# A change to a kernel

A Trainium2 kernel in Tile for eight cores. Each change is traced through the code before it is run; then its result is given, and at the end why.

## The inputs

From the reference program:

~~~python
D_MODEL = 1024
BATCH = 1
SEQ = 512
DEPTH = 2
N_META = 16
BLOCK_Q = 128
MIX_WIDTH = D_MODEL // 2
V_HEAD_DIM = 64
MLA_HEADS = MIX_WIDTH // V_HEAD_DIM
QK_NOPE_DIM = 64
QK_ROPE_DIM = 32
QK_HEAD_DIM = QK_NOPE_DIM + QK_ROPE_DIM
Q_LORA_RANK = 3 * D_MODEL // 8
KV_LORA_RANK = D_MODEL // 4
ROPE_BASE = 10000.0
CONV_WIDTH = MIX_WIDTH
CONV_K = 3
S5_WIDTH = MIX_WIDTH
S5_GROUP = 16
S5_GROUPS = S5_WIDTH // S5_GROUP
S5_STATE = 64
N_BRANCH = 3
D_FF = 128 * ((8 * D_MODEL // 3 + 127) // 128)
ALPHA = (2.0 * DEPTH) ** 0.25
BETA = (8.0 * DEPTH) ** -0.25
LN_EPS = 1e-5
RMS_EPS = 1e-6
IN_SPLITS = (Q_LORA_RANK, KV_LORA_RANK, QK_ROPE_DIM, CONV_WIDTH, CONV_WIDTH, CONV_WIDTH, S5_WIDTH, N_BRANCH * D_MODEL)
D_IN = sum(IN_SPLITS)
kernel_name = "hybrid_mla_shortconv_s5_deepnorm_macaron"
~~~

The reference program's inputs, by name, type and shape, before any split over the cores:

~~~text
x: bfloat16 [1, 512, 1024]
meta: bfloat16 [16, 1024]
ffn1_w_gate: bfloat16 [2, 1024, 2816]
ffn1_w_up: bfloat16 [2, 1024, 2816]
ffn1_w_down: bfloat16 [2, 2816, 1024]
ln1_g: bfloat16 [2, 1024]
ln1_b: bfloat16 [2, 1024]
w_in: bfloat16 [2, 1024, 5792]
mla_q_norm_g: bfloat16 [2, 384]
mla_w_uq: bfloat16 [2, 384, 768]
mla_kv_norm_g: bfloat16 [2, 256]
mla_w_ukv: bfloat16 [2, 256, 1024]
mla_w_o: bfloat16 [2, 512, 1024]
conv_w: bfloat16 [2, 3, 512]
conv_b: bfloat16 [2, 512]
conv_w_out: bfloat16 [2, 512, 1024]
s5_a_re: bfloat16 [2, 32, 64]
s5_a_im: bfloat16 [2, 32, 64]
s5_log_dt: bfloat16 [2, 32]
s5_b_re: bfloat16 [2, 32, 64, 16]
s5_b_im: bfloat16 [2, 32, 64, 16]
s5_c_re: bfloat16 [2, 32, 16, 64]
s5_c_im: bfloat16 [2, 32, 16, 64]
s5_d: bfloat16 [2, 32, 16]
s5_w_glu: bfloat16 [2, 512, 512]
s5_b_glu: bfloat16 [2, 512]
s5_w_out: bfloat16 [2, 512, 1024]
w_o: bfloat16 [2, 1024, 1024]
ln2_g: bfloat16 [2, 1024]
ln2_b: bfloat16 [2, 1024]
ffn2_w_gate: bfloat16 [2, 1024, 2816]
ffn2_w_up: bfloat16 [2, 1024, 2816]
ffn2_w_down: bfloat16 [2, 2816, 1024]
ln3_g: bfloat16 [2, 1024]
ln3_b: bfloat16 [2, 1024]
~~~

## The kernel

This version passes the check below. Parts that the changes do not touch are left out, as marked.

~~~python
import math
import numpy as np
import ml_dtypes
from concourse import mybir
import concourse.bass as bass
G = [list(range(8))]
ACT = mybir.ActivationFunctionType
OP = mybir.AluOpType
BF = mybir.dt.bfloat16
F32 = mybir.dt.float32
I32 = mybir.dt.int32
T, H, S, NT, F = 528, 264, 8, 33, 8
QB = 88
ALPHA = math.sqrt(2.0)
PI = math.pi
TURN = 6.283185
RC = 0.375 * 0.375
MAGIC = 1.5 * 2.0 ** 23
def input_shard_spec():
    a = ("core_a", "core_b", "hbm")
    col = (None, None, a)
    row = (None, a, None)
    return {
        "ffn1_w_gate": col, "ffn1_w_up": col, "ffn1_w_down": row,
        "ffn2_w_gate": col, "ffn2_w_up": col, "ffn2_w_down": row,
        "mla_w_uq": col, "mla_q_norm_g": (None, a), "mla_kv_norm_g": (None, a), "mla_w_ukv": col, "mla_w_o": col,
        "conv_w": (None, None, a), "conv_b": (None, a), "conv_w_out": col,
        "s5_a_re": row, "s5_a_im": row, "s5_log_dt": (None, a),
        "s5_b_re": (None, a, None, None), "s5_b_im": (None, a, None, None),
        "s5_c_re": (None, a, None, None), "s5_c_im": (None, a, None, None),
        "s5_d": row, "s5_w_glu": col, "s5_b_glu": (None, a), "s5_w_out": col,
        "w_o": row,
    }
def _consts():
    pos = np.arange(T, dtype=np.float32)
    inv = (10000.0 ** (-np.arange(0, 32, 2, dtype=np.float32) / 32)).astype(np.float32)
    ang = inv[:, None] * pos[None, :]
    cos, sin = np.cos(ang), np.sin(ang)
    tq = np.ones((128, T), np.float32)
# ... lines 40 to 42 left out
    for o in (64, 96):
        for i in range(32):
            dup[i, o + i] = 1.0
        for i in range(16):
            dup[32 + 16 + i, o + i] = -1.0
            dup[32 + i, o + 16 + i] = 1.0
    ident = np.eye(128, dtype=np.float32)
    mask = np.zeros((128, QB), np.float32)
    for q in range(QB):
# ... lines 52 to 57 left out
    selr[1::16, 1] = 1.0
    cst = np.concatenate([sel, mask, selr], axis=1)
    b = ml_dtypes.bfloat16
    return ident.astype(b), cst.astype(b), np.concatenate([tq, dup, ident], axis=1)
def kernel(tc, ins, outs):
    nc = tc.nc
    V, A, P, PE, SP = nc.vector, nc.scalar, nc.gpsimd, nc.tensor, nc.sync
    from contextlib import ExitStack
    es = ExitStack()
    with es:
        cp = es.enter_context(tc.sbuf_pool(name="cp", bufs=1))
# ... lines 69 to 74 left out
        def pair():
            return pp.tile([128, 2, 512], F32, name="pair", tag="pair")
        def single(shape=(128, 512), dt=F32):
            return ps1.tile(list(shape), dt, name="single", tag="single")
        k_id, k_cst, k_f32 = _consts()
        ident = cp.tile([128, 128], BF, name="ident")[:]
        SP.dma_start(out=ident, in_=nc.inline_tensor(k_id, name="kident")[:, :])
        cst = cp.tile([128, 128 + QB + 2], BF, name="cst")
        sel, mask, selr = cst[:, 0:128], cst[:, 128:128 + QB], cst[:, 128 + QB:130 + QB]
        tqd = cp.tile([128, T + 256], F32, name="tqd")
        tq, dup, identf = tqd[:, 0:T], tqd[:, T:T + 128], tqd[:, T + 128:T + 256]
        m8 = [cp.tile([128, 8, H], BF, name="m8%d" % h) for h in range(2)]
        xg = [[cp.tile([128, 8, H], BF, name="xg%d%d" % (h, i)) for i in range(2)] for h in range(2)]
        rv = [cp.tile([128, 8, H], BF, name="rv%d" % h) for h in range(2)]
        cg = [cp.tile([128, 6, H], BF, name="cg%d" % h) for h in range(2)]
        eb = [cp.tile([128, 16, H], BF, name="eb%d" % h) for h in range(2)]
# ... lines 91 to 96 left out
        cc = es.enter_context(tc.collective(
            replica_groups=G, sems=44,
            shared_outs=flat([xg[0], xg[1], rv, cg, eb])))
        nsem = [0]
        def nxt():
            nsem[0] += 1
            return cc.sems[nsem[0] - 1]
        def reduce_scatter(h, i):
            s = nxt()
            inc = cc.remote_dma_broadcast_einops(rv[h][:], m8[h][:], remote_sem=s,
                                                 rearrange="R p S f -> S p R f")
            cc.wait_inc(s, inc, acquire=[rv[h][:]])
        def gather(dst, src, pat, **sizes):
            s = nxt()
            inc = cc.remote_dma_broadcast_einops(dst, src, remote_sem=s, repeat=pat, sizes=sizes or None)
            cc.wait_inc(s, inc, acquire=[dst])
        def tmp2(tag):
            t = sp.tile([128, 2, 2, H], BF, name="t" + tag, tag=tag, bufs=1)
            return t[:].rearrange("p a b t -> p (a b t)")
        def tmp3(tag):
            t = sp.tile([128, 3, H], F32, name="t" + tag, tag=tag, bufs=1)
            return t[:].rearrange("p a t -> p (a t)").bitcast(BF)[:, 0:1024]
        def tmp4(tag):
            t = sp.tile([128, 3, H], F32, name="t" + tag, tag=tag, bufs=1)
            return t[:, 0:2].rearrange("p a t -> p (a t)")
        blocks = [(0, 16, None), (16, 128, 0), (144, 120, 128),
                  (264, 128, 248), (392, 128, 376), (520, 8, 504)]
        mv = [m[:].rearrange("p s f -> p (s f)") for m in m8]
# ... lines 125 to 127 left out
        def load_block(i):
            t0, n, r = blocks[i]
            src = ins["meta"][:, :] if r is None else ins["x"][0, r:r + n, :]
            SP.dma_start(out=xr[i][0:n, :], in_=src)
        for i in (1, 0, 2):
# ... lines 133 to 135 left out
        W = [dict(), dict()]
        gates = cp.tile([1, 64], BF, name="gates")
        hist = []
        def paced(out, in_):
            if len(hist) > 1:
                n = len(hist)
                SP.dma_start(out=gates[0:1, n % 64:n % 64 + 1], in_=hist[-2])
            SP.dma_start(out=out, in_=in_)
            v = out[0:1] if len(out.shape) == 2 else out[0:1, 0]
            hist.append(v[0:1, 0:1])
        def load_ffn_paced(l, nm):
            alloc_ffn(l, nm)
            wg, wu, wd = W[l][nm]
            for t, n in ((wg, "_w_gate"), (wu, "_w_up")):
                src = ins[nm + n][l].rearrange("(k p) c -> p k c", p=128)
                for k in range(0, 8, 4):
                    paced(t[:, k:k + 4], src[:, k:k + 4])
            d = ins[nm + "_w_down"][l]
            for k in range(2):
                paced(wd[:, k], d[128 * k:128 * k + 128])
            paced(wd[0:96, 2], d[256:352])
        def alloc_ffn(l, nm):
            wg = ffp.tile([128, 8, 352], BF, name="wg", tag="wg")
            wu = ffp.tile([128, 8, 352], BF, name="wu", tag="wu")
            wd = ffp.tile([128, 3, 1024], BF, name="wd", tag="wd")
            W[l][nm] = (wg, wu, wd)
        def load_gate(l, nm):
            alloc_ffn(l, nm)
            SP.dma_start(out=W[l][nm][0][:], in_=ins[nm + "_w_gate"][l].rearrange("(k p) c -> p k c", p=128))
        def load_up(l, nm):
            SP.dma_start(out=W[l][nm][1][:], in_=ins[nm + "_w_up"][l].rearrange("(k p) c -> p k c", p=128))
        def load_ffn(l, nm):
            load_gate(l, nm)
            load_up(l, nm)
        def load_down(l, nm):
            wd = W[l][nm][2]
            d = ins[nm + "_w_down"][l]
            SP.dma_start(out=wd[:, 0:2, :], in_=d[0:256].rearrange("(k p) c -> p k c", p=128))
            SP.dma_start(out=wd[0:96, 2, :], in_=d[256:352])
        def load_win(l):
            w = wp.tile([128, 8, 768], BF, name="win", tag="win")
# ... lines 177 to 188 left out
        def prep_mix(l):
            uq = W[l]["uq"]
            P.tensor_scalar(uq[:, :, 96:112], uq[:, :, 80:96], -1.0, 0.0, OP.mult, OP.add)
            P.tensor_copy(uq[:, :, 112:128], uq[:, :, 64:80])
        def load_mix(l):
            d = W[l]
            uq = wp.tile([128, 3, 128], BF, name="uq", tag="uq")
            wkv = wp.tile([128, 2, 128], BF, name="wkv", tag="wkv")
            wout = wp.tile([128, 3, 4, 128], BF, name="wout", tag="wout")
            glu = wp.tile([128, 4, 128], BF, name="glu", tag="glu")
            wo = wp.tile([128, 1024], BF, name="wo", tag="wo")
            def rows(dst, name, k):
                src = ins[name][l].rearrange("(r k j) c -> k r j c", r=8, k=k)
                for i in range(k):
                    SP.dma_start(out=dst[:, i], in_=src[i])
            rows(uq[:, :, 0:96], "mla_w_uq", 3)
            rows(wkv[:], "mla_w_ukv", 2)
            P.memset(glu[:, :, 0:64], 0.0)
            rows(glu[:, :, 64:128], "s5_w_glu", 4)
            for i, nm in enumerate(("mla_w_o", "conv_w_out", "s5_w_out")):
                rows(wout[:, i], nm, 4)
            SP.dma_start(out=wo[:], in_=ins["w_o"][l])
            d["uq"], d["wkv"] = uq, wkv
            d["out"], d["glu"], d["wo"] = wout, glu, wo
        lnraw = cp.tile([96, 128], BF, name="lnraw")
        prm = cp.tile([128, 3, 4], BF, name="prm")
        braw = cp.tile([128, 2, 4, 16], BF, name="braw")
        craw = cp.tile([128, 2, 2, 64], BF, name="craw")
        sm = cp.tile([128, 2, 8], BF, name="sm")
# ... lines 218 to 225 left out
        load_down(0, "ffn1")
        SP.dma_start(out=braw[:, 0], in_=ins["s5_b_re"].rearrange("l (t g) n h -> (g n) l t h", g=2))
        SP.dma_start(out=braw[:, 1], in_=ins["s5_b_im"].rearrange("l (t g) n h -> (g n) l t h", g=2))
        for i in range(3, 6):
            load_block(i)
        for c, nm in enumerate(("s5_c_re", "s5_c_im")):
            SP.dma_start(out=craw[64:128, :, c, :], in_=ins[nm].rearrange("l g h n -> (g h) l n"))
        for i, nm in enumerate(("ln1_g", "ln1_b", "ln2_g", "ln2_b", "ln3_g", "ln3_b")):
            SP.dma_start(out=lnraw[16 * i:16 * i + 16, :], in_=ins[nm].rearrange("l (f p) -> (l f) p", p=128))
        cw = cp.tile([64, 6], BF, name="cw")
# ... lines 236 to 245 left out
        load_ffn_paced(0, "ffn2")
        idn = [ident[0:b[1], 0:b[1]] for b in blocks[:5]] + [ident[32:40, 32:40]]
        def transpose_block(i):
            t0, n, r = blocks[i]
            h, t0 = divmod(t0, H)
            ps = single((128, 8, 128), BF)
            for f in range(8):
                PE.transpose(ps[:, f, 0:n], xr[i][0:n, f * 128:f * 128 + 128], idn[i])
            (V.tensor_copy if i % 2 else A.copy)(xg[h][1][:, :, t0:t0 + n], ps[:, :, 0:n])
        for i in (1, 0, 2):
            transpose_block(i)
        xown = [None, None]
        def own0(h):
            xo = xp.tile([128, 8, NT], F32, name="xr%d" % h, tag="xr%d" % h)
            V.tensor_copy(xo[:], xg[h][1][:, :, bass.ds(pidv * NT, NT)])
            xown[h] = xo
        half_pi = cp.tile([128, 1], F32, name="half_pi")
        P.memset(half_pi[:], 1.5707963)
        ones = cp.tile([128, 128], BF, name="ones")
        P.memset(ones[:], 1.0 / 1024)
        lnp = cp.tile([128, 6, 2, 8], BF, name="lnp")
        lnE = cp.tile([128, 6, 2, 8, NT], BF, name="lnE")
        def prep_ln():
            ps = single((128, 1024), BF)
            PE.transpose(ps[:, 0:96], lnraw[:, :], ident[0:96, 0:96])
            V.tensor_copy(lnp[:].rearrange("p a l f -> p (a l f)"), ps[:, 0:96])
            for a in range(6):
                V.tensor_copy(lnE[:, a].rearrange("p l f t -> p (l f) t"),
                              lnp[:, a].rearrange("p l f -> p (l f)").unsqueeze(2).broadcast_to([128, 16, NT]))
        smf = cp.tile([128, 2, 8], F32, name="smf")
        tabC = cp.tile([128, 4, T], BF, name="tabC")
        tabS = cp.tile([128, 4, T], BF, name="tabS")
        mag = cp.tile([128, 4], F32, name="mag")
        BT = cp.tile([128, 8, 128], BF, name="BT")
        CT = cp.tile([128, 8, 128], BF, name="CT")
        CTn = cp.tile([128, 4, 128], BF, name="CTn")
        Dm = cp.tile([128, 2, 128], BF, name="Dm")
        bgl = cp.tile([128, 2], F32, name="bgl")
        th = cp.tile([128, 4], F32, name="th")
        posi, pos = tmp2("z1").bitcast(I32), tmp2("z0").bitcast(F32)
        def phase_args(E, sn, cs, an, pos, i):
            E.tensor_scalar(sn, pos, th[:, i:i + 1], 0.0, OP.mult, OP.add)
            yield
            E.tensor_scalar(an, sn, MAGIC, -MAGIC, OP.add, OP.add)
            yield
            E.tensor_sub(sn, sn, an)
            yield
            if E is V:
                V.scalar_tensor_tensor(cs, sn, -1.0, sn, OP.mult, OP.max)
            else:
                E.tensor_scalar(an, sn, 0.0, 2.0, OP.max, OP.mult)
                yield
                E.tensor_sub(cs, an, sn)
            yield
        args = [tmp2(tag).bitcast(F32) for tag in ("pr", "qr", "bs")]
        m8v = m8[0][:].rearrange("p s f -> p (s f)").rearrange("p (j t) -> p j t", j=2)
        def anv(t):
            return t[:, 2:4].rearrange("p a t -> p (a t)").bitcast(F32)
        def phases0():
            args.append(tmp2("z1").bitcast(F32))
            for i in range(2):
                yield from phase_args(V, args[2 * i + 1], args[2 * i], anv(tabC), pos, i)
        def phases1():
            P.iota(posi, pattern=[[1, T]], base=0, channel_multiplier=0)
            P.tensor_copy(pos, posi)
            yield
            args1.extend(tmp4(g) for g in ("gt0", "gt1"))
            args1.extend(m8v[:, j].bitcast(F32) for j in range(2))
            for i in range(2):
                yield from phase_args(P, args1[2 * i + 1], args1[2 * i], anv(tabS), pos, 2 + i)
        args1 = []
        def tables(l, ars):
            for j in (0, 1, 3, 2):
                ar = ars[j]
                A.activation((tabC, tabS)[j % 2][:, 2 * l + j // 2, :], ar, ACT.Sin,
                             scale=(-TURN, TURN)[j % 2], bias=(half_pi[:], 0.0)[j % 2])
        def transpose8(src, dst):
            ps = single((128, 8, 128), BF)
            sv = src.rearrange("p l t c x -> p (l t c) x")
            for i in range(8):
                PE.transpose(ps[:, i, :], sv[:, i, :], ident)
            V.tensor_copy(dst[:], ps[:])
        def prep_small():
            P.tensor_copy(smf[:], sm[:])
            P.tensor_copy(smf[0:64, :, 0:3], cw[:].rearrange("p (l k) -> p l k", l=2))
            P.tensor_scalar(bgl[:], smf[:, :, 4], 0.5, 0.0, OP.mult, OP.add)
            for l in range(2):
                P.tensor_scalar(Dm[:, l], ident, smf[:, l, 5:6], 0.0, OP.mult, OP.add)
        def prep_s5():
            pf = cp.tile([128, 3, 4], F32, name="pf")
            V.tensor_copy(pf[:], prm[:])
            are, aim = pf[:, 0, :], pf[:, 1, :]
            def t4(nm):
                return cp.tile([128, 4], F32, name=nm)
            dt, dm = t4("dt"), t4("dm")
            A.activation(dt[:], pf[:, 2, :], ACT.Exp)
            V.tensor_mul(th[:], dt[:], aim)
            V.tensor_mul(dm[:], dt[:], are)
            A.activation(mag[:], dm[:], ACT.Exp)
            yield
            nn = cp.tile([128, 2, 4], F32, name="nn")
            V.tensor_scalar(th[:], th[:], 1 / (2 * PI), None, OP.mult)
            V.tensor_scalar(nn[:, 0], th[:], MAGIC, -MAGIC, OP.add, OP.add)
            V.tensor_sub(th[:], th[:], nn[:, 0])
            sc = cp.tile([128, 2, 4], F32, name="sc")
            V.tensor_scalar(sc[:, 0], th[:], 0.25, None, OP.add)
            V.tensor_copy(sc[:, 1], th[:])
            V.tensor_scalar(nn[:], sc[:], MAGIC, -MAGIC, OP.add, OP.add)
            V.tensor_sub(sc[:], sc[:], nn[:])
            yield
            A.activation(sc[:], sc[:], ACT.Sin, scale=TURN)
            tables(0, args)
            tables(1, args1)
            rvv = rv[0][:].rearrange("p s f -> p (s f)")
            X = rvv[:, 0:1024].rearrange("p (l t c x) -> p l t c x", l=2, t=2, c=2)
            Y = rvv[:, 1024:2048].rearrange("p (l t c x) -> p l t c x", l=2, t=2, c=2)
            P.memset(X, 0.0)
            P.memset(Y, 0.0)
            yield
            nr, ni, den, t1, t2 = t4("nr"), t4("ni"), t4("den"), t4("t1"), t4("t2")
            cr, ci = t4("cr"), t4("ci")
            V.tensor_mul(nr[:], mag[:], sc[:, 0])
            V.tensor_scalar(nr[:], nr[:], -1.0, None, OP.add)
            V.tensor_mul(ni[:], mag[:], sc[:, 1])
            V.tensor_mul(den[:], are, are)
            V.tensor_mul(t1[:], aim, aim)
            V.tensor_add(den[:], den[:], t1[:])
            V.reciprocal(den[:], den[:])
            V.tensor_mul(t1[:], nr[:], are)
            V.tensor_mul(t2[:], ni[:], aim)
            V.tensor_add(t1[:], t1[:], t2[:])
            V.tensor_mul(cr[:], t1[:], den[:])
            V.tensor_mul(t1[:], ni[:], are)
            V.tensor_mul(t2[:], nr[:], aim)
            V.tensor_sub(t1[:], t1[:], t2[:])
            V.tensor_mul(ci[:], t1[:], den[:])
            yield
            b1 = cp.tile([128, 4, 16], F32, name="b1")
            b2 = cp.tile([128, 4, 16], F32, name="b2")
            bb = cp.tile([128, 2, 2, 2, 16], F32, name="bb")
            crb = cr[:].unsqueeze(2).broadcast_to([128, 4, 16])
            cib = ci[:].unsqueeze(2).broadcast_to([128, 4, 16])
            V.tensor_mul(b1[:], braw[:, 0], crb)
            V.tensor_mul(b2[:], braw[:, 1], cib)
            V.tensor_sub(bb[:, 0].rearrange("p l t h -> p (l t) h"), b1[:], b2[:])
            V.tensor_mul(b1[:], braw[:, 1], crb)
            V.tensor_mul(b2[:], braw[:, 0], cib)
            V.tensor_add(bb[:, 1].rearrange("p l t h -> p (l t) h"), b1[:], b2[:])
            for c in range(2):
                for t in range(2):
                    for g in range(2):
                        o = 64 + (2 * t + g) * 16
                        V.tensor_copy(X[g * 64:g * 64 + 64, :, t, c, o:o + 16],
                                      bb[g * 64:g * 64 + 64, c, :, t, :])
            yield
            transpose8(X, BT)
            yield
            mk = cp.tile([128, 4], F32, name="mk")
            V.reduce_sum(mk[64:128, :], ident[64:128, 64:128].rearrange("p (a b) -> p a b", a=4),
                         axis=mybir.AxisListType.X)
            for t in range(2):
                for g in range(2):
                    for c in range(2):
                        V.tensor_scalar(Y[64:128, :, t, c, g * 64:g * 64 + 64], craw[64:128, :, c],
                                        mk[64:128, 2 * t + g:2 * t + g + 1], 1.0 - 2.0 * c, OP.mult, OP.mult)
            transpose8(Y, CT)
            V.tensor_scalar(CTn[:], CT[:].rearrange("p (i c) x -> p i c x", c=2)[:, :, 0], -1.0, None, OP.mult)
        own0(0)
        class X0:
            def __init__(self, h):
                self.h = h
            def rhs(self, f):
                return xg[self.h][1][:, f]
            def out(self, ap):
                return ap
        class XG:
            def __init__(self, t):
                self.t = t
            def rhs(self, f):
                return self.t[:, :, f * NT:f * NT + NT]
            def out(self, ap):
                return ap.rearrange("p (s t) -> p s t", s=8)
        xcur = [X0(0), X0(1)]
        xlow = [None, None]
        def evac_rows(h, mm, scale, on_dve=False):
            for j in range(4):
                ps = pair()
                for i in range(2):
                    mm(2 * j + i, ps[:, i, 0:H])
                o = m8[h][:].rearrange("p s (f t) -> p f s t", f=8)[:, 2 * j:2 * j + 2]
                src = ps[:, :, 0:H].rearrange("p f (s t) -> p f s t", s=8)
                if on_dve:
                    for i in range(2):
                        V.tensor_scalar(o[:, i], src[:, i], scale, None, OP.mult)
                else:
                    A.activation(o, src, ACT.Copy, scale=scale)
                yield
        def ffn(l, nm, h, ri, on_dve=False):
            wg, wu, wd = W[l][nm]
            x = xcur[h]
            hs = sp.tile([128, 3, H], BF, name="hs", tag="hs")
            for m in range(3):
                n = 128 if m < 2 else 96
                pg, pu = single(), single()
                t = sp.tile([128, H], F32, name="ft", tag="ft")
                for ps, w in ((pg, wg), (pu, wu)):
                    for f in range(8):
                        PE.matmul(x.out(ps[0:n, 0:H]), w[:, f, m * 128:m * 128 + n], x.rhs(f),
                                  start=f == 0, stop=f == 7)
                    if ps is pg:
                        A.activation(t[0:n], ps[0:n, 0:H], ACT.Tanh, scale=0.5)
                        yield
                V.scalar_tensor_tensor(t[0:n], t[0:n], 1.0, pg[0:n, 0:H], OP.add, OP.mult)
                yield
                V.tensor_mul(hs[0:n, m], t[0:n], pu[0:n, 0:H])
                yield
            def mm(f, out):
                for k in range(3):
                    n = 128 if k < 2 else 96
                    PE.matmul(out, wd[0:n, k, f * 128:f * 128 + 128], hs[0:n, k],
                              start=k == 0, stop=k == 2)
            yield from evac_rows(h, mm, 0.25, on_dve)
            reduce_scatter(h, ri)
        def rsqrt(v, n, p, tag, fill=None):
            yi = sp.tile([128, n], I32, name="rq" + tag, tag="rq" + tag)
            y = yi[0:p].bitcast(F32)
            t = sp.tile([128, n], F32, name="rt" + tag, tag="rt" + tag)
            V.tensor_scalar(yi[0:p], v.bitcast(I32), 1, None, OP.logical_shift_right)
            if fill:
                fill()
            yield
            V.tensor_scalar(yi[0:p], yi[0:p], -1.0, 1597463007.0, OP.mult, OP.add)
            yield
            V.tensor_mul(t[0:p], y, v)
            yield
            V.tensor_mul(t[0:p], t[0:p], y)
            yield
            V.scalar_tensor_tensor(t[0:p], t[0:p], -10.0 / 3.0, t[0:p], OP.add, OP.mult)
            yield
            V.scalar_tensor_tensor(y, t[0:p], 5.0, y, OP.add, OP.mult)
            return y
        def layer_norm(l, i, h, last=False):
            pz = single()
            for r in range(8):
                PE.matmul(pz[:, 0:H], ident, rv[h][:, r], start=r == 0, stop=r == 7)
            z = sp.tile([128, 8, NT], F32, name="lnz", tag="lnz")
            V.scalar_tensor_tensor(z[:].rearrange("p f t -> p (f t)"), xown[h][:].rearrange("p f t -> p (f t)"),
                                   ALPHA, pz[:, 0:H], OP.mult, OP.add)
            zz = sp.tile([128, 8, 2, NT], BF, name="zz", tag="zz")
            A.activation(zz[:, :, 1], z[:], ACT.Square)
# ... lines 496 to 500 left out
            ms = sp.tile([128, NT], F32, name="lnm", tag="lnm")
# ... lines 502 to 504 left out
            vr = sp.tile([128, NT], F32, name="lnv", tag="lnv")
            V.scalar_tensor_tensor(vr[:], ps[:, NT:2 * NT], 1e-5, ms[:], OP.add, OP.subtract)
            yield
            vr = yield from rsqrt(vr[:], NT, 128, "ln",
                                  lambda: V.tensor_mul(z[:], z[:], lnE[:, 2 * i, l]))
            V.scalar_tensor_tensor(z[:], z[:], 0.375, vr.unsqueeze(1).broadcast_to([128, 8, NT]), OP.mult, OP.mult)
            yield
            xo = sp.tile([128, 8, NT], BF, name="xo", tag="xo")
            xf = xp.tile([128, 8, NT], F32, name="xr%d" % h, tag="xr%d" % h)
# ... lines 514 to 516 left out
            if last:
                xt = m8[h][0:NT].rearrange("p s f -> p (s f)")[:, 0:1024]
                for i, E in enumerate((V.tensor_copy, A.copy)):
                    ps = single((128, 4, 128), BF)
                    for f in range(4):
                        PE.transpose(ps[0:NT, f, :], xo[:, 4 * i + f, :], ident)
                    E(xt[:, 512 * i:512 * i + 512], ps[0:NT].rearrange("p f c -> p (f c)"))
                store(h, xt)
# ... lines 525 to 529 left out
            if i == 0:
                xl = sp.tile([128, 8, NT], BF, name="xl", tag="xl", bufs=1)
# ... lines 532 to 535 left out
        L = [dict(), dict()]
        def proj_tile(l, h, c0, out, fine=False):
            xs = [xcur[h], xlow[h]] if fine else [xcur[h]]
            for i, x in enumerate(xs):
                for f in range(8):
                    PE.matmul(x.out(out), W[l]["in"][:, f, c0:c0 + 128], x.rhs(f),
                              start=i + f == 0, stop=i == len(xs) - 1 and f == 7)
        def proj_a(l, h):
            d = L[h]
            ps = single()
            proj_tile(l, h, 0, ps[:, 0:H], fine=True)
            d["pa"] = ps
            sq = sp.tile([128, H], BF, name="csq", tag="csq")
            A.activation(sq[0:80], ps[0:80, 0:H], ACT.Square)
            yield
            PE.matmul(ps[:, 0:H], sel[0:80], sq[0:80], start=False, stop=True, skip_group_check=True)
            cs = sp.tile([128, H], BF, name="cs", tag="cs")
            A.activation(cs[0:96], ps[0:96, 0:H], ACT.Copy, scale=smf[0:96, l, 6:7])
            gather(cg[h][:], cs[0:96], "R (k j) t -> S (R j) k t", k=6, j=16)
        def rope(l, h):
            d = L[h]
            ps = d["pa"]
            hs = slice(H * h, H * h + H)
            kc = d["kc"] = kcs[h]
            V.tensor_mul(kc[0:32], ps[96:128, 0:H], tqd[64:96, hs])
            V.tensor_mul(kc[32:64], ps[96:128, 0:H], tqd[96:128, hs])
        def proj_b(l, h):
# ... lines 563 to 565 left out
            bu = sp.tile([128, H], BF, name="bu%d" % h, tag="bu%d" % h, bufs=1)
            A.copy(bu[64:128], p1[64:128, 0:H])
            b32 = sp.tile([64, H], F32, name="b32", tag="b32", bufs=1)
# ... lines 569 to 571 left out
            bs = sp.tile([128, 2, 2, H], BF, name="bs", tag="bs", bufs=1)
# ... lines 573 to 582 left out
            pr = sp.tile([128, 2, 2, H], BF, name="pr", tag="pr", bufs=1)
            qr = sp.tile([128, 2, 2, H], BF, name="qr", tag="qr", bufs=1)
# ... lines 585 to 594 left out
            e2 = sp.tile([128, H], BF, name="e2", tag="e2")
            d["e2"] = e2
            y = sp.tile([64, H], F32, name="cy", tag="cy", bufs=1)
            y2 = sp.tile([64, H], F32, name="cy2", tag="cy2", bufs=1)
            o = H * h
            P.tensor_scalar(y[:], uc[:, o:o + H], smf[0:64, l, 0:1], smf[0:64, l, 3:4], OP.mult, OP.add)
            P.tensor_scalar(y2[:], uc[:, o + 1:o + 1 + H], smf[0:64, l, 1:2], 0.0, OP.mult, OP.add)
            P.tensor_add(y[:], y[:], y2[:])
            yield
            P.tensor_scalar(y2[:], uc[:, o + 2:o + 2 + H], smf[0:64, l, 2:3], 0.0, OP.mult, OP.add)
            P.tensor_add(y[:], y[:], y2[:])
            P.tensor_mul(e2[0:64], y[:], b32[:])
        def scan(l, h):
            d = L[h]
            bs = d["bs"]
            z = sp.tile([128, 2, 2, H], BF, name="z%d" % h, tag="z%d" % h, bufs=1)
            zp = L[0].get("z") if h else None
            d["z"] = z
            for t in range(2):
                for c in range(2):
                    V.tensor_tensor_scan(z[:, t, c], mag[:, 2 * l + t:2 * l + t + 1].broadcast_to([128, H]),
                                         bs[:, t, c],
                                         zp[:, t, c, H - 1:H] if h else 0.0, OP.mult, OP.add)
                yield
        def proj_u(l, h):
            d = L[h]
            p2 = single()
            proj_tile(l, h, 256, p2[:, 0:H], fine=True)
            xb = sp.tile([128, H], F32, name="xb", tag="xb")
            A.copy(xb[64:128], p2[0:64, 0:H])
            yield
            V.tensor_mul(uc[:, 2 + H * h:2 + H * h + H], p2[64:128, 0:H], xb[64:128])
        def proj_c(l, h):
            d = L[h]
            gt = sp.tile([128, 3, H], F32, name="gt%d" % h, tag="gt%d" % h, bufs=1)
            for i in range(3):
                ps = single()
                proj_tile(l, h, 384 + 128 * i, ps[:, 0:H])
                A.activation(gt[:, i], ps[:, 0:H], ACT.Tanh, scale=0.5)
                d["gt"] = gt
                yield
        def s5_y(l, h):
            d = L[h]
            z = d["z"]
            pr = sp.tile([128, 2, 2, H], BF, name="pr2", tag="pr", bufs=1)
            qr = sp.tile([128, 2, 2, H], BF, name="qr2", tag="qr", bufs=1)
# ... lines 641 to 655 left out
            sq = sp.tile([128, H], F32, name="gsq", tag="gsq", bufs=1)
            A.activation(sq[r], ps[r, 0:H], ACT.Square)
            yield
            V.tensor_scalar(sq[r], sq[r], 0.044715, 1.0, OP.mult, OP.add)
            V.tensor_mul(sq[r], sq[r], ps[r, 0:H])
            th = sp.tile([128, H], BF, name="gth", tag="gth")
            A.activation(th[r], sq[r], ACT.Tanh, scale=math.sqrt(2 / PI))
            yield
            V.scalar_tensor_tensor(d["e2"][r], th[r], 1.0, ps[r, 0:H], OP.add, OP.mult)
            gather(e2g[h], d["e2"][:], "R (k j) t -> S (R j) k t", k=8, j=16)
        def glu(l, h):
            d = L[h]
            ps = single()
            for k in range(4):
                PE.matmul(ps[:, 0:H], W[l]["glu"][:, k], e2g[h][:, 4 + k], start=k == 0, stop=k == 3)
            r = slice(64, 128)
            th = sp.tile([128, H], BF, name="uth", tag="gth")
            A.activation(th[r], ps[r, 0:H], ACT.Tanh, scale=0.25, bias=bgl[r, l:l + 1])
            e3 = sp.tile([128, H], BF, name="e3", tag="e3")
            V.scalar_tensor_tensor(e3[r], th[r], 1.0, d["e2"][r], OP.add, OP.mult)
            gather(e3g[h], e3[r], "R (k j) t -> S (R j) k t", k=4, j=16)
        def attn(l, h):
# ... lines 678 to 691 left out
            v6 = sp.tile([128, 6], F32, name="v6", tag="v6")
            sv = st[0:QB, 0:6].rearrange("p (b a) -> p a b", a=2)
            V.tensor_scalar(v6[0:QB, 0:3], sv[:, 1], 1.0 / 256 / RC, 1e-6 / RC, OP.mult, OP.add)
            V.tensor_scalar(v6[0:QB, 3:6], sv[:, 0], 0.25 / RC, 96e-6 / RC, OP.mult, OP.add)
            yield
            rs = yield from rsqrt(v6[0:QB], 6, QB, "at")
# ... lines 698 to 701 left out
            qf = sp.tile([128, H], F32, name="qf", tag="qf", bufs=1)
            V.tensor_mul(qf[:], pq[:, 0:H], tq[:, hs])
            qh = sp.tile([128, H], BF, name="qh", tag="qh")
            A.copy(qh[:], qf[:])
            ql = sp.tile([128, H], BF, name="ql", tag="ql")
# ... lines 707 to 715 left out
            ot = sp.tile([64, H], BF, name="ot", tag="ot")
            yield
            pts = []
            def norm(qb):
                mx, pt, nk = pts[qb]
                if nk > 512:
                    V.tensor_add(mx[0:QB, 2:3], mx[0:QB, 2:3], mx[0:QB, 3:4])
                V.reciprocal(mx[0:QB, 3:4], mx[0:QB, 2:3])
                V.tensor_scalar(pt[0:QB, 0:nk], pt[0:QB, 0:nk], mx[0:QB, 3:4], None, OP.mult)
            for qb in range(3):
                gb = 3 * h + qb
# ... lines 727 to 734 left out
                for a, b in ((qs, kh), (qs, kl), (qsl, kh)):
# ... lines 736 to 738 left out
                    PE.matmul(sf[0:QB, doff:doff + QB], a, b[:, base:nk],
                              start=a is qs and b is kh and (base == 0 or doff == 512), stop=False, skip_group_check=True)
                PE.matmul(sf[0:QB, doff:doff + QB], ident[0:QB, 0:QB], mask[0:QB], start=False, stop=True, skip_group_check=True)
                mx = sp.tile([128, 4], F32, name="mx", tag="mx")
                pt = sp.tile([128, 6 * QB], BF, name="pt", tag="pt", bufs=3)
                rq = rs[:, 3 + qb:4 + qb]
                if nk <= 512:
                    V.reduce_max(mx[0:QB, 0:1], sf[0:QB, 0:nk], axis=mybir.AxisListType.X)
                    V.tensor_scalar(mx[0:QB, 1:2], mx[0:QB, 0:1], rq, -1.0, OP.mult, OP.mult)
                    A.activation(pt[0:QB, 0:nk], sf[0:QB, 0:nk], ACT.Exp, bias=mx[0:QB, 1:2], scale=rq,
                                 accum_out=mx[0:QB, 2:3])
                else:
                    V.reduce_max(mx[0:QB, 0:1], sf[0:QB, 0:base], axis=mybir.AxisListType.X)
                    V.reduce_max(mx[0:QB, 1:2], sf[0:QB, doff:doff + QB], axis=mybir.AxisListType.X)
                    V.tensor_scalar(mx[0:QB, 1:2], mx[0:QB, 0:1], mx[0:QB, 1:2], -1.0, OP.max, OP.mult)
                    V.tensor_mul(mx[0:QB, 1:2], mx[0:QB, 1:2], rq)
                    A.activation(pt[0:QB, 0:base], sf[0:QB, 0:base], ACT.Exp, bias=mx[0:QB, 1:2], scale=rq,
# ... lines 756 to 763 left out
            def tr(qb):
                mx, pt, nk = pts[qb]
                tp = single((128, 6 * QB), BF)
                for b in range(3 * h + qb + 1):
                    PE.transpose(tp[0:QB, b * QB:b * QB + QB], pt[0:QB, b * QB:b * QB + QB], ident[0:QB, 0:QB])
                pT = sp.tile([128, 6 * QB], BF, name="pT", tag="pT")
                A.copy(pT[0:QB, 0:nk], tp[0:QB, 0:nk])
                tcs.append(pT)
            def pv(qb):
                op = single()
                gb = 3 * h + qb
                for b in range(gb + 1):
                    PE.matmul(op[:, 0:QB], vh[0:QB, b, :], tcs[qb][0:QB, b * QB:b * QB + QB], start=b == 0, stop=b == gb)
                A.copy(ot[:, qb * QB:qb * QB + QB], op[0:64, 0:QB])
# ... lines 778 to 788 left out
        def mix(l, h):
# ... lines 790 to 792 left out
            for i, src in ((1, e2g[h]), (0, e4g[h]), (2, e3g[h])):
# ... lines 794 to 796 left out
                m = sp.tile([128, H], F32, name="mm", tag="mm", bufs=3)
                V.scalar_tensor_tensor(m[:], d["gt"][:, i], 1.0, ps[:, 0:H], OP.add, OP.mult)
                acc.append(m)
            V.tensor_add(acc[0][:], acc[0][:], acc[1][:])
            mx = sp.tile([128, H], BF, name="mx", tag="mixb")
            V.scalar_tensor_tensor(mx[:], acc[2][:], 0.25, acc[0][:], OP.mult, OP.add)
            yield
            def mm(f, out):
                PE.matmul(out, W[l]["wo"][:, f * 128:f * 128 + 128], mx[:], start=True, stop=True)
            yield from evac_rows(h, mm, 0.5)
            reduce_scatter(h, 1)
        uc = cp.tile([64, T + 2], F32, name="uc")
        kh = cp.tile([128, T], BF, name="kh")
        kl = cp.tile([128, T], BF, name="kl")
        vh = cp.tile([128, 6, 128], BF, name="vh")
# ... lines 812 to 814 left out
        for h in range(2):
            k = cp.tile([128, H], F32, name="kc%d" % h)
            P.memset(k[64:128], 0.0)
            kcs.append(k)
            k = cp.tile([128, 3, 128], F32, name="kt%d" % h)
            P.memset(k[:, :, 64:128], 0.0)
            kts.append(k)
        def store(h, xt):
            gather(fin[h], xt, "R t (a f) -> S (a t) R f", a=2)
            o = outs[0][0]
            for a in range(2):
                cs = slice(a * 512, a * 512 + 512)
                src = fin[h][a * NT:a * NT + NT]
                if h:
                    SP.dma_start(out=o[248:512, cs].rearrange("(r t) c -> t r c", r=8), in_=src)
                else:
                    SP.dma_start(out=o[0:17, cs], in_=src[16:NT, 0])
                    SP.dma_start(out=o[17:248, cs].rearrange("(r t) c -> t r c", r=7), in_=src[:, 1:8])
        def run(*gens):
            for g in gens:
                for _ in g or ():
                    pass
        def step(g, n=1):
            for _ in range(n):
                next(g, None)
        def weave(main, side, at):
            i = 0
            for _ in main:
                i += 1
                if i in at:
                    step(side)
            run(side)
        def once(f, *a):
            f(*a)
            return
            yield
# ... lines 851 to 857 left out
                    def h():
                        i = 0
                        while True:
                            i += 1
                            print('MARK B %s.%d x %s' % (nm, i, nc.get_next_instruction_name()))
                            try:
                                next(r)
                            except StopIteration:
                                print('MARK E %s.%d x %s' % (nm, i, nc.get_next_instruction_name()))
                                return
                            print('MARK E %s.%d x %s' % (nm, i, nc.get_next_instruction_name()))
                            yield
                    return h()
                return r
            return g
        ffn = _wr('ffn', ffn)
        layer_norm = _wr('layer_norm', layer_norm)
        proj_a = _wr('proj_a', proj_a)
        proj_b = _wr('proj_b', proj_b)
        proj_c = _wr('proj_c', proj_c)
        proj_u = _wr('proj_u', proj_u)
        rope = _wr('rope', rope)
        scan = _wr('scan', scan)
        s5_y = _wr('s5_y', s5_y)
        attn = _wr('attn', attn)
        glu = _wr('glu', glu)
        mix = _wr('mix', mix)
        es.enter_context(tc.manual_schedule())
        def zipped(a, b, n):
            for _ in range(n):
                step(a)
                step(b)
        def ffn_ln(f, n, last=0):
            step(f, 4)
            step(n)
            step(f)
            step(n)
            step(f)
            step(n, 3)
            step(f, 2)
            step(n, 2)
            step(f)
            step(n)
            if last:
                run(f)
            run(n, f)
        es.enter_context(tc.manual_schedule())
        sp5, ph0, ph1 = prep_s5(), phases0(), phases1()
        step(ph1)
        a = ffn(0, "ffn1", 0, 0)
        step(a, 3)
        step(sp5)
        step(a, 3)
        step(sp5)
        step(a, 3)
        for i in range(3, 6):
            transpose_block(i)
        own0(1)
        step(ph1, 3)
        run(a)
        prep_ln()
        b = ffn(0, "ffn1", 1, 0, on_dve=True)
        lnA = layer_norm(0, 0, 0)
        step(b, 3)
        step(ph1, 2)
        step(ph0, 2)
        step(lnA)
        run(ph1)
        step(b)
        step(lnA)
        step(b)
        step(lnA)
        step(ph0)
        step(lnA)
        step(ph0)
        step(lnA)
        step(b)
        step(ph0)
        step(lnA, 3)
        step(ph0)
        step(b, 3)
        run(lnA, ph0)
        step(sp5)
        run(b)
        step(sp5, 2)
        prep_small()
        prep_mix(0)
        load_ffn_paced(1, "ffn1")
        for l in range(2):
            if l:
                ffn_ln(ffn(l, "ffn1", 0, 0), layer_norm(0, 2, 1))
                ffn_ln(ffn(l, "ffn1", 1, 0), layer_norm(l, 0, 0))
            cA, aA, bA, lnB = proj_c(l, 0), proj_a(l, 0), proj_b(l, 0), layer_norm(l, 0, 1)
            cB, aB, bB = proj_c(l, 1), proj_a(l, 1), proj_b(l, 1)
            atA, atB = attn(l, 0), attn(l, 1)
            sA, sB = s5_y(l, 0), s5_y(l, 1)
            zA, zB = scan(l, 0), scan(l, 1)
            mA, mB = mix(l, 0), mix(l, 1)
            if l:
                step(cA)
            step(aA)
            rope(l, 0)
            step(lnB)
            step(aA)
            if l == 0:
                step(sp5)
            step(bA)
            if l == 0:
                run(sp5)
            step(lnB)
            step(bA)
            step(atA)
            for _ in range(6):
                step(lnB)
                step(atA)
                step(bA)
            run(lnB)
            run(proj_u(l, 0))
            step(bA, 2)
            step(cA, 3)
            step(zA)
            step(atA)
            step(cB, 2)
            step(zA)
            step(atA)
            step(sA, 4)
            step(atA)
            step(sA)
            step(atA)
            step(sA)
            step(aB)
            step(bB)
            step(atA)
            step(sA)
            step(aB)
            step(atA)
            rope(l, 1)
            step(bB)
            step(atA)
            glu(l, 0)
            run(atA)
            step(bB, 4)
            step(cB)
            step(mA)
            uB = proj_u(l, 1)
            step(atB)
            step(atB)
            step(bB)
            step(atB)
            step(mA)
            step(bB)
            step(atB, 2)
            run(mA)
            step(uB)
            step(atB, 2)
            run(uB)
            if l == 0:
                load_win(1)
            lnA = layer_norm(l, 1, 0)
            step(zB)
            step(atB)
            step(zB)
            step(lnA)
            step(atB)
            step(bB, 2)
            step(lnA)
            zipped(lnA, sB, 4)
            step(lnA, 2)
            run(lnA)
            step(atB)
            step(sB)
            step(atB)
            step(sB)
            step(atB)
            step(sB)
            step(atB)
            f = ffn(l, "ffn2", 0, 2)
            step(f)
            step(atB)
            step(f)
            run(atB)
            step(f)
            glu(l, 1)
            step(f, 2)
            step(mB)
            step(f)
            run(mB)
            if l == 0:
                load_mix(1)
            step(f, 3)
            n = layer_norm(l, 1, 1)
            step(n)
            step(f)
            step(n)
            step(f)
            step(n, 6)
            step(f)
            run(n, f)
            f, n = ffn(l, "ffn2", 1, 2), layer_norm(l, 2, 0, last=l == 1)
            ffn_ln(f, n, l)
            if l == 0:
                load_ffn_paced(1, "ffn2")
                prep_mix(1)
        run(layer_norm(1, 2, 1, last=True))
~~~

## The check

Each version is built for the chip and then run in the instruction-level simulator with its race detector on. The run must end, and the outputs must be finite and agree with the reference within bounds. A version can fail by a data race, a semaphore race, a deadlock, NaN or inf, wrong values, a read of memory that it has not written, or a refusal by the build. The simulator fills memory that was never written with NaN and refuses most reads of bytes that still belong to an earlier tile. Tile gives a tile its slot at its first write; tiles of one tag take their slots in the order in which the code first writes them, while other ready work may be reordered; a deadlock over slots is found when the kernel is built.

## Change 1, to the kernel above

~~~diff
--- before.py
+++ after.py
@@ -331,6 +331,9 @@
             P.tensor_scalar(bgl[:], smf[:, :, 4], 0.5, 0.0, OP.mult, OP.add)
             for l in range(2):
                 P.tensor_scalar(Dm[:, l], ident, smf[:, l, 5:6], 0.0, OP.mult, OP.add)
+        rvv = rv[0][:].rearrange("p s f -> p (s f)")
+        X = rvv[:, 0:1024].rearrange("p (l t c x) -> p l t c x", l=2, t=2, c=2)
+        Y = rvv[:, 1024:2048].rearrange("p (l t c x) -> p l t c x", l=2, t=2, c=2)
         def prep_s5():
             pf = cp.tile([128, 3, 4], F32, name="pf")
             V.tensor_copy(pf[:], prm[:])
@@ -342,6 +345,14 @@
             V.tensor_mul(th[:], dt[:], aim)
             V.tensor_mul(dm[:], dt[:], are)
             A.activation(mag[:], dm[:], ACT.Exp)
+            den, t1, t2 = t4("den"), t4("t1"), t4("t2")
+            V.tensor_mul(den[:], are, are)
+            V.tensor_mul(t1[:], aim, aim)
+            V.tensor_add(den[:], den[:], t1[:])
+            V.reciprocal(den[:], den[:])
+            mk = cp.tile([128, 4], F32, name="mk")
+            V.reduce_sum(mk[64:128, :], ident[64:128, 64:128].rearrange("p (a b) -> p a b", a=4),
+                         axis=mybir.AxisListType.X)
             yield
             nn = cp.tile([128, 2, 4], F32, name="nn")
             V.tensor_scalar(th[:], th[:], 1 / (2 * PI), None, OP.mult)
@@ -356,58 +367,46 @@
             A.activation(sc[:], sc[:], ACT.Sin, scale=TURN)
             tables(0, args)
             tables(1, args1)
-            rvv = rv[0][:].rearrange("p s f -> p (s f)")
-            X = rvv[:, 0:1024].rearrange("p (l t c x) -> p l t c x", l=2, t=2, c=2)
-            Y = rvv[:, 1024:2048].rearrange("p (l t c x) -> p l t c x", l=2, t=2, c=2)
-            P.memset(X, 0.0)
-            P.memset(Y, 0.0)
-            yield
-            nr, ni, den, t1, t2 = t4("nr"), t4("ni"), t4("den"), t4("t1"), t4("t2")
-            cr, ci = t4("cr"), t4("ci")
-            V.tensor_mul(nr[:], mag[:], sc[:, 0])
-            V.tensor_scalar(nr[:], nr[:], -1.0, None, OP.add)
-            V.tensor_mul(ni[:], mag[:], sc[:, 1])
-            V.tensor_mul(den[:], are, are)
-            V.tensor_mul(t1[:], aim, aim)
-            V.tensor_add(den[:], den[:], t1[:])
-            V.reciprocal(den[:], den[:])
-            V.tensor_mul(t1[:], nr[:], are)
-            V.tensor_mul(t2[:], ni[:], aim)
-            V.tensor_add(t1[:], t1[:], t2[:])
-            V.tensor_mul(cr[:], t1[:], den[:])
-            V.tensor_mul(t1[:], ni[:], are)
-            V.tensor_mul(t2[:], nr[:], aim)
-            V.tensor_sub(t1[:], t1[:], t2[:])
-            V.tensor_mul(ci[:], t1[:], den[:])
+            yield
+            nr, ni, cr, ci = t4("nr"), t4("ni"), t4("cr"), t4("ci")
+            P.tensor_mul(nr[:], mag[:], sc[:, 0])
+            P.tensor_scalar(nr[:], nr[:], 1.0, -1.0, OP.mult, OP.add)
+            P.tensor_mul(ni[:], mag[:], sc[:, 1])
+            P.tensor_mul(t1[:], nr[:], are)
+            P.tensor_mul(t2[:], ni[:], aim)
+            P.tensor_add(t1[:], t1[:], t2[:])
+            P.tensor_mul(cr[:], t1[:], den[:])
+            P.tensor_mul(t1[:], ni[:], are)
+            P.tensor_mul(t2[:], nr[:], aim)
+            P.tensor_sub(t1[:], t1[:], t2[:])
+            P.tensor_mul(ci[:], t1[:], den[:])
             yield
             b1 = cp.tile([128, 4, 16], F32, name="b1")
             b2 = cp.tile([128, 4, 16], F32, name="b2")
             bb = cp.tile([128, 2, 2, 2, 16], F32, name="bb")
             crb = cr[:].unsqueeze(2).broadcast_to([128, 4, 16])
             cib = ci[:].unsqueeze(2).broadcast_to([128, 4, 16])
-            V.tensor_mul(b1[:], braw[:, 0], crb)
-            V.tensor_mul(b2[:], braw[:, 1], cib)
-            V.tensor_sub(bb[:, 0].rearrange("p l t h -> p (l t) h"), b1[:], b2[:])
-            V.tensor_mul(b1[:], braw[:, 1], crb)
-            V.tensor_mul(b2[:], braw[:, 0], cib)
-            V.tensor_add(bb[:, 1].rearrange("p l t h -> p (l t) h"), b1[:], b2[:])
+            P.tensor_mul(b1[:], braw[:, 0], crb)
+            P.tensor_mul(b2[:], braw[:, 1], cib)
+            P.tensor_sub(bb[:, 0].rearrange("p l t h -> p (l t) h"), b1[:], b2[:])
+            P.tensor_mul(b1[:], braw[:, 1], crb)
+            P.tensor_mul(b2[:], braw[:, 0], cib)
+            P.tensor_add(bb[:, 1].rearrange("p l t h -> p (l t) h"), b1[:], b2[:])
             for c in range(2):
                 for t in range(2):
                     for g in range(2):
                         o = 64 + (2 * t + g) * 16
-                        V.tensor_copy(X[g * 64:g * 64 + 64, :, t, c, o:o + 16],
+                        P.tensor_copy(X[g * 64:g * 64 + 64, :, t, c, o:o + 16],
                                       bb[g * 64:g * 64 + 64, c, :, t, :])
             yield
             transpose8(X, BT)
             yield
-            mk = cp.tile([128, 4], F32, name="mk")
-            V.reduce_sum(mk[64:128, :], ident[64:128, 64:128].rearrange("p (a b) -> p a b", a=4),
-                         axis=mybir.AxisListType.X)
             for t in range(2):
                 for g in range(2):
                     for c in range(2):
-                        V.tensor_scalar(Y[64:128, :, t, c, g * 64:g * 64 + 64], craw[64:128, :, c],
+                        P.tensor_scalar(Y[64:128, :, t, c, g * 64:g * 64 + 64], craw[64:128, :, c],
                                         mk[64:128, 2 * t + g:2 * t + g + 1], 1.0 - 2.0 * c, OP.mult, OP.mult)
+            yield
             transpose8(Y, CT)
             V.tensor_scalar(CTn[:], CT[:].rearrange("p (i c) x -> p i c x", c=2)[:, :, 0], -1.0, None, OP.mult)
         own0(0)
@@ -922,6 +921,7 @@
         step(ph1, 2)
         step(ph0, 2)
         step(lnA)
+        P.memset(rvv[:, 0:2048], 0.0)
         run(ph1)
         step(b)
         step(lnA)
@@ -936,11 +936,12 @@
         step(lnA, 3)
         step(ph0)
         step(b, 3)
+        step(sp5)
         run(lnA, ph0)
+        prep_small()
         step(sp5)
         run(b)
-        step(sp5, 2)
-        prep_small()
+        step(sp5)
         prep_mix(0)
         load_ffn_paced(1, "ffn1")
         for l in range(2):
@@ -957,13 +958,13 @@
                 step(cA)
             step(aA)
             rope(l, 0)
-            step(lnB)
-            step(aA)
             if l == 0:
                 step(sp5)
+            step(lnB)
+            if l == 0:
+                step(sp5)
+            step(aA)
             step(bA)
-            if l == 0:
-                run(sp5)
             step(lnB)
             step(bA)
             step(atA)
@@ -973,6 +974,8 @@
                 step(bA)
             run(lnB)
             run(proj_u(l, 0))
+            if l == 0:
+                run(sp5)
             step(bA, 2)
             step(cA, 3)
             step(zA)
@@ -1024,11 +1027,8 @@
             zipped(lnA, sB, 4)
             step(lnA, 2)
             run(lnA)
-            step(atB)
-            step(sB)
-            step(atB)
-            step(sB)
-            step(atB)
+            step(sB, 2)
+            step(atB, 2)
             step(sB)
             step(atB)
             f = ffn(l, "ffn2", 0, 2)
@@ -1036,9 +1036,9 @@
             step(atB)
             step(f)
             run(atB)
+            step(f, 2)
+            glu(l, 1)
             step(f)
-            glu(l, 1)
-            step(f, 2)
             step(mB)
             step(f)
             run(mB)
~~~

### Trace

1. Hunks in order.
 - `rvv`, `X`, `Y` leave `prep_s5` and become views of `rv[0]`, columns 0 to 2047, defined outside it.
 - The first `prep_s5` segment gains `den`, `t1`, `t2`, `mk` on VectorE.
 - The third segment loses the two `P.memset` calls. `nr` to `ci`, `b1`, `b2`, `bb` and the copies into `X` move from VectorE to GpSimd.
 - The `Y` products move to GpSimd, and a new `yield` precedes `transpose8(Y, CT)`.
 - `P.memset(rvv[:, 0:2048], 0.0)` is issued after the first `step(lnA)`.
 - A `step(sp5)` now comes before `run(lnA, ph0)`; `prep_small()` moves up; one `step(sp5)` follows `run(b)`.
 - In layer 0, `sp5` is stepped twice around `step(lnB)` and finished after `proj_u(l, 0)`.
 - `sB`, `atB`, `f` and `glu(l, 1)` are reordered near the end of the mixing part.

2. Does the early memset of `rv[0]` destroy data still needed? `layer_norm` in its first segment issues `PE.matmul(pz[:, 0:H], ident, rv[h][:, r], ...)` for r = 0 to 7 with h = 0. All eight reads are ahead of the memset in code order, so this is a write after read within one tracked tile. The later printed writer of `rv[0]` is `reduce_scatter(0, 1)` from `mix(0, 0)`, which follows `run(sp5)`. Lines 496 to 500 of the listing are left out; the `pz` reads stand before them. No fault is seen here.

3. Are the new GpSimd operands legal? `mag`, `sc`, `are`, `aim`, `den`, `braw`, `bb`, `X`, `craw`, `mk` and `Y` all live in SBUF. None is in PSUM, which GpSimd cannot touch according to the Trainium skill's PSUM page. `t1` is shared between the VectorE `den` part and the later GpSimd part, and it is one tracked tile. `mk[64:128]` is written in the first segment and read on those same partitions. Operands close.

4. Segments of the new `prep_s5`:
 - S1 ends after `mk`.
 - S2 ends after `V.tensor_sub(sc[:], sc[:], nn[:])`.
 - S3 is the `Sin` on `sc`, then `tables(0, args)` and `tables(1, args1)`.
 - S4 is `nr` to `ci`; S5 is `bb` and `X`; S6 is `transpose8(X, BT)`; S7 is `Y`; S8 is `transpose8(Y, CT)` and `CTn`.

 During `a`, `step(sp5)` runs twice, giving S1 and S2. The third call is the added one after `step(b, 3)`, so S3 is issued there. Before the change the third call came after `run(lnA, ph0)`.

5. Question: is everything that S3 reads already issued at the new place? `tables(0, args)` visits j = 0, 1, 3, 2 and reads `args[0]`, `args[1]`, `args[3]`, `args[2]`. The writers are in `phases0`: `phase_args(V, args[2 * i + 1], args[2 * i], anv(tabC), pos, i)`. Each VectorE call has four yields: after the multiply by `th`, after the MAGIC step into `an`, after `E.tensor_sub(sn, sn, an)`, and after `V.scalar_tensor_tensor(cs, sn, -1.0, sn, OP.mult, OP.max)`.

6. Count of `ph0` steps before the added `step(sp5)`. `step(ph0, 2)` gives 2. The single `step(ph0)` calls follow: one after the third `step(lnA)`, one after the next `step(lnA)`, one after `step(b)`, and one after `step(lnA, 3)`. The total is 6. By hand:
 - Trip 1: `args` gets its fourth member, `args[1]` = pos × th[0].
 - Trip 2: `an` = rounded `args[1]`.
 - Trip 3: `args[1]` −= `an`.
 - Trip 4: `args[0]` = |`args[1]`|.
 - Trip 5: `args[3]` = pos × th[1].
 - Trip 6: `an` = rounded `args[3]`.
 
 Trips 7 and 8, `args[3]` −= `an` and the write of `args[2]`, remain for `run(lnA, ph0)`, which is now after S3.

7. State of `args[2]` when S3 is issued. It is `tmp2("bs").bitcast(F32)`, made by `args = [tmp2(tag).bitcast(F32) for tag in ("pr", "qr", "bs")]`. Its sole writer is trip 8. `tmp2` makes a fresh tile with `bufs=1`, so no other name writes this tile; the `bs` tile of `proj_b` is a later tile of the same tag. S3 ends its first `tables` call with j = 2: `A.activation(tabC[:, 1, :], args[2], ACT.Sin, scale=-TURN, bias=half_pi[:])`. That ScalarE read has no earlier write to depend on. A tile receives its slot at its first write, and here the read precedes any write. Each engine's issue order is fixed by the code under `tc.manual_schedule()`, and dependency tracking, which follows the order of the code across engines too, cannot turn a read that precedes its writer into a read after it. This is a read of a tile that was never written, on every schedule.

8. Other damage at the same place. Also, `args[3]` at j = 3 holds the unreduced product from trip 5, so `tabS[:, 1, :]` takes a sine of an unreduced argument. Also, `anv(tabC)` is `tabC[:, 2:4]`, holding `an` for trip 7. `tables(1, args1)` writes `tabC[:, 2, :]` and `tabC[:, 3, :]` in S3, ahead of trip 7, so trip 7 would subtract overwritten scratch. These could be wrong values, but the unwritten read at j = 2 comes before `tables(1, args1)`.

9. Is `args1` ready? `run(ph1)` stands well before the added step, so all four members are written. The early S3 harms the `ph0` half alone.

10. `prep_small` now follows `run(lnA, ph0)` and reads `sm`, `cw` and `ident`. The printed definition of `sm` and `cw` precedes it, though their loads are partly left out. It gives `smf` before `proj_a`, which is still later.

11. Remaining `sp5` calls: S4 after `prep_small()`, S5 after `run(b)`, S6 after `rope(0, 0)`, S7 after `step(lnB)`, S8 at `run(sp5)` after `proj_u`. `BT` is made before `step(bA)`. `CT` and `CTn` are made before `step(sA, 4)`. The `proj_b` and `s5_y` lines that use them are partly left out, but the placement precedes `s5_y` entirely. No fault rests on these.

12. Reordering near `lnA`: `sB` had four trips in `zipped`, then three more singles; now 2 plus 1, the same three. `atB` had three singles between them and a fourth before `f`; now 2 plus 1 before `f`, one fewer, and `run(atB)` takes up the remainder before `glu(l, 1)`. The `ffn` steps before `glu(l, 1)` go from three to four and the total stays. Bodies of `attn` are partly left out, so the single-tag order inside cannot be fully traced.

13. Weighing. The read of `args[2]` ahead of trip 8 is certain and is met early, ahead of the clobbered `tabC` scratch and any output comparison. How the builder words a read of a tile without a slot is not known; the fault itself is a read of memory that no instruction has written. The forecast is failure of that class; finite wrong values or a build refusal are the lesser alternatives.

Verdict before the run: it reads memory that it has not written, or goes out of bounds (chance of passing: 3 in 100).

### Result

The version read memory that it had not written, or went out of bounds.

~~~text
concourse.bass_interp.WorkerFailure: Worker process crashed during simulation: 1 (exit code 1), 2 (exit code 1), 3 (exit code 1), 4 (exit code 1), 5 (exit code 1), 6 (exit code 1), 7 (exit code 1), 8 (exit code 1)
Worker 1 raised RuntimeError: Attempt to read data for sbuf tensor tbs_298 (id: 60) accessed memory that's uninitialized
(The other workers' errors are in this exception's `raised`, and on stderr.)
~~~

## Trying a fix

Steps 6 and 7 found it: the message's uninitialized `tbs_298`, reported by worker 1, is `args[2]`, the `tmp2("bs")` tile read by the third `sp5` segment before `ph0` trip 8. The added `step(sp5)` must follow `run(lnA, ph0)`, which also cures step 8.

~~~diff
--- before.py
+++ after.py
@@ -937,6 +937,6 @@
         step(ph0)
         step(b, 3)
+        run(lnA, ph0)
         step(sp5)
-        run(lnA, ph0)
         prep_small()
         step(sp5)
~~~

All eight `ph0` trips now precede `tables`, so `args[2]` is written, `args[3]` is reduced and the scratch in `tabC` is free. Seven `step(sp5)` calls and the final `run(sp5)` still match the eight segments. What remains is what the first fault hid: GpSimd operands that start at partition 64. The other hunks traced above showed no fault, so a pass is likely. Chance of passing: 85 in 100.

The patched version passed the check.

The run confirms that the fault is cured and that nothing it hid fails the check; the patched version was not run on a chip. The cause's "must follow `run(lnA, ph0)`" is too strong: the tables need only the end of `ph0`. The patch gives up issuing them ahead of what was left of `lnA`; `run(ph0)` before `step(sp5)` is another place to mend, which no run tested.

## Why change 1 failed

The rule comes from the code and the message: dependencies follow the order in which instructions are issued, so a read placed before its only writer has nothing to wait for. Before the change the third `step(sp5)` stood after `run(lnA, ph0)`, and that order alone protected the reads in `tables(0, args)`.

On a chip, not run, the sine would take whatever bytes the slot held, and the layer 0 tables would be wrong, so harm follows from the code.

The trace in hindsight. Steps 6 and 7 decided the case and hold: the recount gives 2 + 1 + 1 + 1 + 1 = 6 of 8 yields.

Step 8 named two further effects that no message shows, and only the unreduced `args[3]` would reach a table. Trip 7 would subtract overwritten `tabC` scratch and trip 8 would follow from it, but the printed code reads `args` only in `tables(0, args)`, which is already issued by then. So step 8 gave the scratch more weight than it has. The patched version has neither effect, since `ph0` ends before `tables` is issued.

The doubt in step 13 about how the fault would be reported is settled: the simulator raised it, not the build. Steps 2, 10, 11 and 12 touched left-out lines, and the verdict did not rest on them. The patched version keeps the moves they traced and passed, though no run tested any of those hunks alone.

To carry over. When a change moves a generator's step earlier among interleaved generators, count the yields already taken by each generator that produces its inputs, and check that, for every tile it reads, the last write whose value it needs has been issued.
